# A change to a kernel

A Trainium2 kernel in Tile. Each change is traced through the code before it is run; then its result is given, and at the end why.

## The inputs

From the reference program:

~~~python
D_MODEL = 1024
BATCH = 1
SEQ = 256
DEPTH = 2
D_FF = 2816
HEAD_DIM = 64
N_Q_HEADS = 16
N_KV_HEADS = 2
Q_PER_KV = N_Q_HEADS // N_KV_HEADS
ATTN_WIDTH = N_Q_HEADS * HEAD_DIM
KV_WIDTH = N_KV_HEADS * HEAD_DIM
WINDOW = 128
ATTN_BLOCK = 128
SGU_CHUNK = 128
SGU_GROUPS = 8
SGU_GROUP_CH = 128
SGU_WIDTH = SGU_GROUPS * SGU_GROUP_CH
IN_SPLIT_SIZES = (ATTN_WIDTH, KV_WIDTH, KV_WIDTH, SGU_WIDTH, SGU_WIDTH, D_MODEL, D_MODEL)
IN_WIDTH = sum(IN_SPLIT_SIZES)
IN_SPLIT_POINTS = tuple(int(p) for p in np.cumsum(IN_SPLIT_SIZES)[:-1])
RMS_EPS = 1e-6
LN_EPS = 1e-5
MASK_VALUE = -1e30
N_MEM = 256
MIX_WIDTH = D_MODEL
N_GROUPS = 4
GROUP_WIDTH = MIX_WIDTH // N_GROUPS
CONF_WIDTH = 31
HG_HEADS = 4
HG_DK = GROUP_WIDTH // HG_HEADS
HG_DV = GROUP_WIDTH // HG_HEADS
HG_CHUNK = 64
SC_WIDTH = 3
MLA_HEADS = 4
MLA_NOPE = 64
MLA_ROPE = 32
MLA_V = GROUP_WIDTH // MLA_HEADS
MLA_Q_LORA = 256
MLA_KV_LORA = 128
ROPE_BASE = 10000.0
Q_BLOCK = 128
XA_HEADS = 4
XA_HEAD_DIM = 64
def setup_inputs(seed=0):
    out = dict(first_inputs(seed))
    for name, value in second_inputs(seed + 1).items():
        if name != "x":
            out[name + "_2"] = value
    return out
def setup_inputs(seed=0):
    import zlib
    import numpy as np
    out = dict(_drawn_inputs(seed))
    spreads = {}
    factors = {'attn_sinks': 3.644,
     'sgu_ln_g': 2.894,
     'sgu_ln_b': 7.043,
     'g_mix_2': 4.994,
     'a_dw_b_2': 8.0,
     'a_ln_g_2': 8.0,
     'a_ln_b_2': 8.0,
     'h_onorm_g_2': 8.0,
     'c_dw_b_2': 8.0,
     'm_qa_g_2': 8.0,
     'm_kva_g_2': 8.0,
     'm_qn_g_2': 8.0,
     'm_kn_g_2': 8.0,
     'g_branch_2': 8.0,
     'g_xq_2': 8.0,
     'g_mem_2': 8.0,
     'x_qn_g_2': 8.0,
     'x_kn_g_2': 8.0,
     'g_ffn_2': 8.0}
    for name, (base, spread) in spreads.items():
        noise = np.random.default_rng([zlib.crc32(name.encode()), seed]).standard_normal(out[name].shape)
        drawn = base * np.exp(spread * noise) if base else spread * noise
        out[name] = __import__('jax').numpy.asarray(drawn.astype(out[name].dtype))
    for name, factor in factors.items():
        out[name] = (out[name] * factor).astype(out[name].dtype)
    return out
~~~

## The kernel

This version passes the check below. Parts that the changes do not touch are left out, as marked.

~~~python
from contextlib import ExitStack
import numpy as np
import concourse.bass as bass
import concourse.tile as tile
from concourse import mybir
F32 = mybir.dt.float32
F32R = mybir.dt.float32r
I32 = mybir.dt.int32
U8 = mybir.dt.uint8
AF = mybir.ActivationFunctionType
ALU = mybir.AluOpType
AX = mybir.AxisListType
P = 128
DEPTH = 2
ADD, SUB, MUL, MAX = ALU.add, ALU.subtract, ALU.mult, ALU.max
# ... lines 16 to 21 left out
def _consts():
    i = np.arange(P)
    ident = np.eye(P, dtype=np.float32)
# ... lines 25 to 27 left out
    ones = np.ones((P, P), np.float32)
    c00 = (np.eye(P) - 1.0 / 256).astype(np.float32)
    c01 = np.full((P, P), -1.0 / 256, np.float32)
    sel = np.zeros((P, 16), np.float32)
# ... lines 32 to 38 left out
    sel[64:, 6] = np.tile(inv, 4)
# ... lines 40 to 57 left out
SW = np.concatenate([np.arange(16, 32), np.arange(16)])
AH = np.concatenate([np.concatenate([np.arange(64) + 64 * c, np.arange(64) + 64 * (8 + c)]) for c in range(8)])
def layout(**inp):
    A = {k: np.asarray(v) for k, v in inp.items()}
    D = {}
# ... lines 63 to 96 left out
    pv = []
    for l in range(DEPTH):
# ... lines 99 to 103 left out
        D[f"xwkv_{l}"] = np.stack(_tiles(A["x_wkv_2"][l], [hk, hk + 64], 8))
        D[f"xwo_{l}"] = np.concatenate(_tiles(A["x_wo_2"][l], c4, 2), axis=1)
        D[f"fw1_{l}"] = np.stack(_tiles(A["f_w13_2"][l], ff, 8))
        D[f"fw2_{l}"] = np.stack(_tiles(A["f_w2_2"][l], c4, 22))
        e = lambda n: A[n + "_2"][l]
        rope = lambda g: np.concatenate([g, g[64 + SW]])
        taps = lambda w: np.concatenate([w[:, :P].T, w[:, P:].T], axis=1)
        pv.append(np.concatenate([_cols(v) for v in (
            e("g_mix"), e("a_ln_g"), e("a_ln_b"), e("a_dw_b"), e("h_onorm_g"), e("c_dw_b"), e("m_qa_g"), e("m_kva_g"),
# ... lines 113 to 118 stand in the diff
    def __init__(self, tc, ctx, I, out, dbg=None):
        self.tc, self.nc, self.I, self.O, self.dbg = tc, tc.nc, I, out, dbg
        nc = tc.nc
        self.V, self.S, self.G, self.T = nc.vector, nc.scalar, nc.gpsimd, nc.tensor
        pool = lambda n, b, **k: ctx.enter_context(tc.tile_pool(name=n, bufs=b, **k))
        self.cp = pool("const", 1)
        self.wr = pool("wraw", 3)
        self.wh = pool("whi", 4)
        self.wl = pool("wlo", 4)
        self.u2 = pool("u2", 26)
# ... lines 129 to 135 stand in the diff
        return self.u2.tile(list(shape), dt, tag="u2", name="u2")
    def quad(self, dt=F32, shape=(P, 4, 256)):
        return self.u4.tile(list(shape), dt, tag="u4", name="u4")
    def tmp(self, shape=(P, 512)):
        return self.tp.tile(list(shape), F32, tag="t", name="t")
    def aux(self, shape):
        return self.ax.tile(list(shape), F32, tag="ax", name="ax")
    def sm(self, n, tag):
        return self.sp.tile([P, n], F32, tag=tag, name=tag)
    def consts(self):
        nc, I = self.nc, self.I
        cf = self.cp.tile([P, 6 * P + 16], F32, name="cf")
        nc.sync.dma_start(out=cf, in_=I["cf"][:, :6 * P + 16])
        self.ident, self.s_le_t, self.cmask, self.ones, self.c00, self.c01 = (
            cf[:, i * P:(i + 1) * P] for i in range(6))
        self.sel = lambda i, n=1: cf[:, 6 * P + i:6 * P + i + n]
# ... lines 152 to 160 left out
        pv = self.cp.tile([P, DEPTH * NPV1], F32, name="pv1")
# ... lines 162 to 171 left out
    def pvec(self, l, name, c, half=False):
        o = l * NPV1 + PV1[name] + c
        return (self.hp1 if half else self.pv1)[:, o:o + 1]
    def wload(self, src, n):
        raw = self.wr.tile([P, 2048], F32, tag="wr", name="wr")
        self.nc.sync.dma_start(out=raw[:, :n], in_=src)
        parts = []
        for o in range(0, n, 1024):
            m = min(1024, n - o)
            hi = self.wh.tile([P, 1024], F32R, tag="wh", name="wh")
# ... lines 182 to 191 left out
    def mm3(self, out, a, b, start, stop):
        T = self.T
        T.matmul(out, a[0], b[0], start=start, stop=False, skip_group_check=True)
        T.matmul(out, a[0], b[1], start=False, stop=False, skip_group_check=True)
        T.matmul(out, a[1], b[0], start=False, stop=stop, skip_group_check=True)
    def gemm(self, srcs, ks, x, width=256):
        ps = self.mm.tile([P, width // P, 256], F32, tag="mm", name="mm")
        nk = ks[-1][1]
        for src, (k0, k1) in zip(srcs, ks):
            w = self.wload(src, (k1 - k0) * width)
            for k in range(k0, k1):
                for m in range(width // P):
                    self.mm3(ps[:, m, :], w((k - k0) * width + m * P, P), x(k), k == 0 and m == 0, k == nk - 1)
        return ps
    def gemm_tok(self, src, nk, x, width=256):
        ps = self.mm.tile([P, 2, width], F32, tag="mm", name="mm")
        w = self.wload(src, nk * width)
        for k in range(nk):
            for b in range(2):
                xb = tuple(a[:, b * P:(b + 1) * P] for a in x(k))
                self.mm3(ps[:, b, :], xb, w(k * width, width), k == 0 and b == 0, k == nk - 1)
        return ps
    def split(self, src, g=None, dst=None):
        u = dst() if dst else self.unit(F32R, (P, 2, 256))
        hi, lo = u[:, 0, :], u[:, 1, :]
        if g is None:
            self.S.copy(hi, src)
            self.V.tensor_tensor(lo, src, hi.bitcast(F32), SUB)
        else:
            self.S.activation(hi, src, AF.Copy, scale=g)
            self.V.scalar_tensor_tensor(lo, src, g, hi.bitcast(F32), MUL, SUB)
        return hi, lo
    def pairs(self):
        free = []
        def get():
            if not free:
                t = self.quad(F32R, (P, 2, 2, 256))
# ... lines 229 to 238 stand in the diff
            if n <= 2:
                for i in range(n):
                    c = slice(i, i + 1)
                    V.scalar_tensor_tensor(out[:, c], q[:, c], u[:, c], q[:, c], MUL, MUL)
            else:
                V.tensor_tensor(out, q, u, MUL)
                V.tensor_tensor(out, out, q, MUL)
        vsq(h, z, v, False)
        V.scalar_tensor_tensor(h, h, -10.0 / 3, h, ADD, MUL)
        V.scalar_tensor_tensor(z, h, 5.0, z, ADD, MUL)
        vsq(h, z, w, True)
        V.scalar_tensor_tensor(y, h, 0.5625, z, ADD, MUL)
        return y
    def ssq_tok(self, sqs):
        ps = self.aux([P, 2])
        for i, q in enumerate(sqs):
            for b in range(2):
                self.T.matmul(ps[:, b:b + 1], q[:, b * P:(b + 1) * P], self.ones[:, 0:1],
                              start=i == 0 and b == 0, stop=i == len(sqs) - 1, skip_group_check=True)
        return ps
    def rowb(self, r):
        ps = self.aux([P, 256])
# ... lines 261 to 263 left out
    def rowb_sb(self, r):
        ps = self.rowb(r)
        t = self.rp.tile([P, 256], F32, tag="rb", name="rb")
        self.S.copy(t, ps)
        return t
    def add_sq(self, a, sq):
        if a is None:
            return sq
        t = self.tmp()
        self.G.tensor_tensor(t, a, sq, ADD)
        return t
    def fold(self, a):
        t = self.tmp((P, 256))
        self.G.tensor_tensor(t, a[:, :256], a[:, 256:], ADD)
        return t
    def square(self, src):
# ... lines 280 to 296 stand in the diff
        rb = self.rowb(r)
        old, self.xs = self.xs, [None] * 4
        def update(c):
            j, h = divmod(c, 2)
            if h == 0:
                self.xs[j] = self.unit(F32, (P, 2, 256))
            t = self.tmp((P, 256))
            self.V.scalar_tensor_tensor(t, ys[j][:, h, :], gcol(c), rb, MUL, MUL)
            self.G.tensor_tensor(self.xs[j][:, h, :], old[j][:, h, :], t, ADD)
        return update
    def y_evac(self, ps):
        y = self.unit(F32, (P, 2, 256))
        sq = self.square(ps)
        self.V.tensor_copy(y, ps)
        return y, sq
    def scale_evac(self, ps, rb):
        t = self.tmp((P, 2, 256))
        self.V.tensor_tensor(t, ps, rb[:, None, :].to_broadcast([P, 2, 256]), MUL)
        return t
# ... lines 316 to 321 stand in the diff
            self.S.activation(s, t[:, 0, :], AF.Silu)
            p = self.tmp((P, 256))
            self.G.tensor_tensor(p, s, t[:, 1, :], MUL)
            acts.append(self.split(p, dst=room))
        for m in range(4):
            ks = [(0, 8), (8, 16), (16, 22)]
# ... lines 328 to 337 stand in the diff
        for h in range(2):
            k = slice(h * 64, h * 64 + 64)
            pa = self.aux([P, 3, P])
            T.matmul(pa[:, 0, :], qc[k, 0:P], kT[k, 0:P], start=True, stop=True)
            T.matmul(pa[:, 1:3, :], qc[k, P:256], kT[k, :], start=True, stop=True)
            V.tensor_tensor(s[:, h, :], pa[:, 0, :], self.cmask, ADD)
            S.copy(s[:, 2 + h, :], pa[:, 1, :])
            V.copy_predicated(s[:, 2 + h, :], self.cm, pa[:, 2, :])
        o = l * 32 + c * 4
        m, nm, den, es = self.sm(4, "am"), self.sm(4, "an"), self.sm(4, "ad"), self.sm(4, "ae")
# ... lines 348 to 351 left out
        for i in range(4):
            S.activation(p[:, i, :], s[:, i, :], AF.Exp, bias=nm[:, i:i + 1], scale=0.125,
                         accum_out=den[:, i:i + 1])
# ... lines 355 to 360 left out
        pt = self.aux([P, 4, P])
        for i in range(4):
            T.transpose(pt[:, i, :], p[:, i, :], self.ident)
        t = self.ap_.tile([P, 3, 2, P], F32, tag="pt", name="pt")
# ... lines 365 to 367 left out
        po = self.aux([P, 256])
        for h in range(2):
            k = slice(h * 64, h * 64 + 64)
            T.matmul(po[k, 0:P], vb[:, 0, k], t[:, 0, h, :], start=True, stop=True)
            T.matmul(po[k, P:256], vb[:, 1, k], t[:, 1, h, :], start=True, stop=False)
            T.matmul(po[k, P:256], vb[:, 0, k], t[:, 2, h, :], start=False, stop=True)
        return self.split(po, dst=room)
    def mix1(self, l):
        V, S, T, G, I = self.V, self.S, self.T, self.G, self.I
        wt, bs = self.quad(F32, (P, 8, P)), self.quad(F32, (P, 8, P))
# ... lines 378 to 384 stand in the diff
        for j in range(4):
            ps = self.gemm([win[j]], K8, x)
            u = self.unit(F32, (P, 2, 256))
            V.tensor_tensor(u, ps, rb[:, None, :].to_broadcast([P, 2, 256]), MUL)
            q += [u[:, 0, :], u[:, 1, :]]
        ps = self.gemm([win[4]], K8, x)
        kv = self.unit(F32, (P, 2, 256))
        V.tensor_tensor(kv, ps, rb[:, None, :].to_broadcast([P, 2, 256]), MUL)
        pv = self.aux([P, 2, P])
        for b in range(2):
            T.transpose(pv[:, b, :], kv[:, 1, b * P:(b + 1) * P], self.ident)
        vb = self.ap_.tile([P, 2, P], F32, tag="vb", name="vb", bufs=1)
# ... lines 397 to 404 left out
        gates, ya, room = [], [], self.pairs()
# ... lines 406 to 413 left out
        for j in range(4):
            ps = self.gemm_tok(win[13 + j], 8, x)
            for b in range(2):
                S.activation(vg[b][j // 2][:, (j % 2) * 256:(j % 2) * 256 + 256], ps[:, b, :], AF.Gelu,
                             scale=r[:, b:b + 1])
        for b in range(2):
            st = self.sm(12, "st")
# ... lines 421 to 424 left out
            rs = self.rstd(mv[:, 1:2], 1, 1.0, 1e-5)
# ... lines 426 to 451 left out
        mg, room = [], self.pairs()
        half = self.cp_half
# ... lines 454 to 461 left out
        ev = [self.y_evac(self.gemm([I[f"wo_{l}"][j]], K8, lambda k: mg[k])) for j in range(4)]
        self.update = self.post_norm([e[0] for e in ev], [e[1] for e in ev], lambda c: self.pvec(l, "mp", c))
    def p2(self, l, name, c=0, n=1):
        o = l * NPV2 + PV2[name] + c
        return self.pv2[:, o:o + n]
    def rope_tables(self):
        V = self.V
        R = slice(64, 128)
# ... lines 470 to 486 left out
        t = self.cp.tile([P, 256], F32, name="rope")
        self.S.activation(t[R], a[R], AF.Sin)
        V.tensor_scalar(t[R], t[R], self.sel(8)[R], None, MUL)
        self.rope = t
    def lower_bounds(self):
        V = self.V
# ... lines 493 to 497 left out
        self.S.activation(e0, e0, AF.Exp)
        self.S.activation(e1, e1, AF.Exp)
        V.tensor_tensor(e0, e0, e1, ADD)
        V.reciprocal(e0, e0)
        V.tensor_tensor(e1, e1, e0, MUL)
        t = self.cp.tile([P, 12], F32, name="lb")
        V.tensor_scalar(t[:, 0:4], e1, 0.5, 0.5, MUL, ADD)
# ... lines 505 to 584 stand in the diff
            t = self.tmp((P, 256))
            self.V.scalar_tensor_tensor(t, y[:, c, :], self.p2(l, "gb", 2 * i + c), rb, MUL, MUL)
            out.append(self.split(t))
        return out
    def hgrn(self, l, qs, th, v):
        V, S, T, G = self.V, self.S, self.T, self.G
        u = lambda: self.unit(F32, (P, 2, 256))
# ... lines 592 to 628 left out
        tok = lambda a, n: slice(a, a + n)
        row = lambda h: slice(h * 64, h * 64 + 64)
        acc = self.hp.tile([P, 2, 4, 32], F32, tag="acc", name="acc")
        def small(i, km, qm):
# ... lines 633 to 649 left out
        diag = [self.unit(F32, (P, 4, P)) for h in range(2)]
        off = [self.unit(F32, (P, 2, 2, P)) for h in range(2)]
# ... lines 652 to 654 left out
        for m in (32, 64):
            step(m // 2)
            for h in range(2):
                ps = self.aux([P, 4, m])
                for i in range(P // m):
                    p0, t0 = i * m, (i ^ 1) * m
                    kt, qt = (kb, qb) if i & 1 else (kf, qf)
                    for c in range(2):
                        for b in range(2):
                            T.matmul(ps[p0:p0 + m, c * 2 + b, :], kt[row(h), c, tok(b * P + p0, m)],
                                     qt[row(h), c, tok(b * P + t0, m)], start=True, stop=True)
                for i in range(P // m):
                    p0, t0 = i * m, (i ^ 1) * m
                    S.copy(diag[h][p0:p0 + m, :, t0:t0 + m], ps[p0:p0 + m])
        step(64)
        for h in range(2):
            ps = self.aux([P, 2, 2, P])
            for c in range(2):
# ... lines 673 to 686 stand in the diff
            a = self.mp.tile([P, 256], F32, tag=f"cv{n}{c}", name="cv")
            self.V.tensor_scalar(a, h[:, c, 0:256], w(c * n), b(c), MUL, ADD)
            for k in range(1, n):
                if False:
                    t = self.tp.tile([P, 256], F32, tag="cvp", name="cvp", bufs=3)
                    self.S.activation(t, h[:, c, k:k + 256], AF.Copy, scale=w(c * n + k))
                    self.G.tensor_tensor(a, a, t, ADD)
                else:
# ... lines 695 to 730 stand in the diff
        g = lambda j: self.gemm([w[j]], [(0, 8)], x)
        cat = [None] * 4
        f2 = lambda t: t.rearrange("p a b -> p (a b)")
        rbc = rb[:, None, :].to_broadcast([P, 2, 256])
        ha = self.unit(F32, (P, 2, 256))
        V.tensor_tensor(ha, g(0), rbc, MUL)
        t = self.scale_evac(g(1), rb)
        S.activation(t, t, AF.Tanh, scale=0.5)
        hpad = self.mp.tile([P, 2, 286], F32, tag="hpad", name="hpad")
        G.memset(hpad[:, :, 0:15], 0.0)
# ... lines 741 to 747 stand in the diff
            h = self.unit(F32, (P, 2, 256))
            S.activation(h, t, AF.Tanh, scale=0.5)
            th.append(h)
        qps = g(6)
        qsb = self.unit(F32, (P, 2, 256))
        S.copy(f2(qsb), f2(qps))
        ps = self.gemm_tok(w[7], 8, x)
# ... lines 755 to 763 stand in the diff
        cpad = self.mp.tile([P, 2, 258], F32, tag="cpad", name="cpad")
        G.memset(cpad[:, :, 0:1], 0.0)
        G.memset(cpad[:, :, 257:258], 0.0)
        G.tensor_tensor(cpad[:, :, 1:257], t, rbc, MUL)
# ... lines 768 to 791 stand in the diff
            T.matmul(pc[:, c, :], self.c00, ca[c], start=True, stop=False)
            T.matmul(pc[:, c, :], self.c01, ca[1 - c], start=False, stop=True)
        sq = self.square(pc)
        xc = self.tmp((P, 2, 256))
        V.tensor_copy(xc, pc)
        ra = self.rstd(self.ssq_tok([sq[:, 0:256], sq[:, 256:512]]), 2, 1.0 / 256, 1e-6)
        rba = self.rowb(ra)
        ya = self.unit(F32, (P, 2, 256))
        for c in range(2):
            t = self.tmp((P, 256))
            V.scalar_tensor_tensor(t, xc[:, c, :], self.p2(l, "alg", c), rba, MUL, MUL)
            V.tensor_scalar(t, t, self.p2(l, "alb", c), None, ADD)
# ... lines 804 to 815 stand in the diff
        xq = [self.split(cq[:, c, :], self.p2(l, "qa", c)) for c in range(2)]
        sqk = self.square(ck)
        xk = [self.split(ck[:, 0, :], self.p2(l, "kva"))]
        R, R2, H = slice(64, 96), slice(96, 128), slice(64, 128)
        krr = self.unit(F32, (P, 2, 256))
        V.scalar_tensor_tensor(krr[H, 0, :], ck[H, 1, :], self.p2(l, "kn")[H], self.rope[H], MUL, MUL)
        V.tensor_copy(krr[R, 1, :], krr[R2, 0, :])
        V.tensor_tensor(krr[R, 1, :], krr[R, 0, :], krr[R, 1, :], ADD)
        V.tensor_copy(krr[R2, 1, :], krr[R, 1, :])
        st = self.aux([P, 8])
        for b in range(2):
            t = slice(b * P, b * P + P)
            t2 = slice(256 + b * P, 256 + b * P + P)
# ... lines 829 to 843 stand in the diff
            qps = self.aux([P, 2, 256])
# ... lines 845 to 851 stand in the diff
            for h in range(2):
                self.mm3(kps[:, h, :], wk((2 * c + h) * P, P), xk[0], h == 0, True)
            S.copy(f2(kh[0:64, 2 * c:2 * c + 2, :]), f2(kps[0:64]))
            S.activation(f2(skh[:, 2 * c:2 * c + 2, :]), f2(kps), AF.Square)
        pv = self.aux([P, 2, 256])
        for b in range(2):
# ... lines 858 to 866 stand in the diff
            for h in range(4):
# ... lines 868 to 906 stand in the diff
            xn = self.unit(F32, (P, 2, 256))
            self.V.tensor_tensor(xn, ps, self.xs[j], ADD)
            new.append(xn)
# ... lines 910 to 925 stand in the diff
            ps = self.mm.tile([P, 2, 256], F32, tag="mm", name="mm")
            for k in range(2):
                for m in range(2):
                    self.mm3(ps[:, m, :], w(j * 512 + k * 256 + m * P, P), o[k], k == 0 and m == 0, k == 1)
# ... lines 930 to 936 stand in the diff
        hf = self.cp.tile([P, 1], F32, name="half")
        self.V.memset(hf, 0.5)
# ... lines 939 to 944 stand in the diff
            self.xs.append(u)
        self.rope_tables()
        self.lower_bounds()
        if stop != 10:
            with self.tc.tile_pool(name="attn", bufs=2) as self.ap_:
                for l in range(DEPTH):
# ... lines 951 to 953 left out
                    if stop == l:
                        for c in range(8):
                            self.update(c)
# ... lines 957 to 962 stand in the diff
                    self.ffn2(l)
        for j in range(4):
            self.nc.sync.dma_start(out=self.O[:, j * 512:(j + 1) * 512],
                                   in_=self.xs[j].rearrange("p a b -> p (a b)"))
def kernel(**inputs):
# ... lines 968 to 971 left out
    I = {k: nc.dram_tensor(k, a.shape, mybir.dt.from_np(a.dtype), kind="ExternalInput").ap() for k, a in arrays.items()}
# ... lines 973 to 978 left out
~~~

## The check

Each version is built for the chip and then run in the instruction-level simulator with its race detector on. The run must end, and the outputs must be finite and agree with the reference within bounds. A version can fail by a data race, a semaphore race, a deadlock, NaN or inf, wrong values, a read of memory that it has not written, or a refusal by the build. The simulator fills memory that was never written with NaN and refuses most reads of bytes that still belong to an earlier tile. Tile gives a tile its slot at its first write; tiles of one tag take their slots in the order in which the code first writes them, while other ready work may be reordered; a deadlock over slots is found when the kernel is built.

## Change 1, to the kernel above

~~~diff
--- before.py
+++ after.py
@@ -113,6 +113,7 @@
             e("g_branch"), e("g_xq"), e("g_mem"), e("g_ffn"), np.tile(e("x_qn_g"), 2), np.tile(e("x_kn_g"), 2),
             rope(e("m_qn_g")), rope(e("m_kn_g")), np.concatenate([e("m_kn_g")[:64], np.ones(64, np.float32)]))] + [taps(e("a_dw_w")), taps(e("c_dw_w"))]
             + [_cols(A["h_gamma_2"][:, d].reshape(-1)) for d in range(2)], axis=1))
+    D["onorm"] = A["h_onorm_g_2"]
     D["pv2"] = np.ascontiguousarray(np.concatenate(pv, axis=1))
     return D
 class Net:
@@ -129,7 +130,7 @@
         self.u4 = pool("u4", 11)
         self.tp = pool("tmp", 5)
         self.rp = pool("rowb", 4)
-        self.sp = pool("small", 4)
+        self.sp = pool("small", 3)
         self.mm = pool("psmm", 3, space=bass.MemoryType.PSUM)
         self.ax = pool("psax", 5, space=bass.MemoryType.PSUM)
     def unit(self, dt=F32, shape=(P, 512)):
@@ -229,10 +230,13 @@
                 free.extend([t[:, 0], t[:, 1]])
             return free.pop(0)
         return get
-    def rstd(self, src, n, scale, eps):
+    def rstd(self, src, n, scale=None, eps=None):
         V = self.V
-        v, w, z, h, y = (self.sm(n, f"{t}{n}") for t in "vwzhy")
-        V.tensor_scalar(v, src, scale, eps, MUL, ADD)
+        w, z, h, y = (self.sm(n, f"{t}{n}") for t in "wzhy")
+        v = src
+        if scale is not None:
+            v = self.sm(n, f"v{n}")
+            V.tensor_scalar(v, src, scale, eps, MUL, ADD)
         V.tensor_scalar(z.bitcast(I32), v.bitcast(I32), -0.5, float(0x5F3759DF), MUL, ADD)
         V.tensor_scalar(w, v, -27.0 / 1024, None, MUL)
         def vsq(out, q, u, last):
@@ -280,17 +284,25 @@
         sq = self.tmp()
         self.S.activation(sq, src.rearrange("p a b -> p (a b)"), AF.Square)
         return sq
+    def sum_sq(self):
+        a = None
+        for j in range(4):
+            a = self.add_sq(a, self.square(self.xs[j]))
+        return self.ssq_tok([self.fold(a)])
+    def eps_of(self, st):
+        e = self.sm(2, "eD")
+        self.V.tensor_scalar(e, st, 1e-6 / 1024, 1e-12, MUL, ADD)
+        return e
     def pre_norm(self, gcol, update=None):
-        x, a = [], None
+        x = []
         for j in range(4):
             for c in (2 * j, 2 * j + 1):
                 if update:
                     update(c)
                 x.append(self.split(self.xs[j][:, c % 2, :], gcol(c)))
-        for j in range(4):
-            a = self.add_sq(a, self.square(self.xs[j]))
-        r = self.rstd(self.ssq_tok([self.fold(a)]), 2, 1.0 / 1024, 1e-6)
-        return (lambda k: x[k]), r, self.rowb_sb(r)
+        st = self.sum_sq()
+        r = self.rstd(st, 2, 1.0 / 1024, 1e-6)
+        return (lambda k: x[k]), r, self.rowb_sb(r), st
     def post_norm(self, ys, sqs, gcol):
         a = self.add_sq(self.add_sq(sqs[0], sqs[1]), sqs[2])
         r = self.rstd(self.ssq_tok([self.fold(a), sqs[3][:, :256], sqs[3][:, 256:]]), 2, 1.0 / 1024, 1e-6)
@@ -316,6 +328,8 @@
     def ffn(self, w1, w2, x, rb):
         acts, room = [], self.pairs()
         for j in range(22):
+            if j == 10 and self.rm is None:
+                self.mem_stat()
             ps = self.gemm([w1[j]], [(0, 8)], x)
             t = self.scale_evac(ps, rb)
             s = self.tmp((P, 256))
@@ -328,10 +342,15 @@
             srcs = [w2[m][:, a * 256:b * 256] for a, b in ks]
             yield self.gemm(srcs, ks, lambda k: acts[k])
     def ffn1(self, l, n):
-        x, r, rb = self.pre_norm(lambda c: self.pvec(l, f"f{n}g", c), self.update)
-        ev = [self.y_evac(ps) for ps in self.ffn(self.I[f"f{n}w1_{l}"], self.I[f"f{n}w2_{l}"], x, rb)]
+        x, r, rb, st = self.pre_norm(lambda c: self.pvec(l, f"f{n}g", c), self.update)
+        ev, fill = [], self.fill()
+        for j, ps in enumerate(self.ffn(self.I[f"f{n}w1_{l}"], self.I[f"f{n}w2_{l}"], x, rb)):
+            ev.append(self.y_evac(ps))
+            if j == 2:
+                fill()
         self.update = self.post_norm([e[0] for e in ev], [e[1] for e in ev],
                                      lambda c: self.pvec(l, f"f{n}p", c, True))
+        fill()
     def attn_chunk(self, l, c, qc, kT, vb, room):
         V, S, T = self.V, self.S, self.T
         s = self.ap_.tile([P, 4, P], F32, tag="s", name="s")
@@ -378,7 +397,7 @@
         self.nc.sync.dma_start(out=wt.rearrange("p a b -> p (a b)"), in_=I[f"sguw_{l}"])
         self.nc.sync.dma_start(out=bs.rearrange("p a b -> p (a b)"), in_=I[f"sgub_{l}"].partition_broadcast(P))
         G.tensor_tensor(wt, wt, self.s_le_t[:, None, :].to_broadcast([P, 8, P]), MUL)
-        x, r, rb = self.pre_norm(lambda c: self.pvec(l, "mg", c), self.update)
+        x, r, rb, st = self.pre_norm(lambda c: self.pvec(l, "mg", c), self.update)
         win = I[f"win_{l}"]
         K8 = [(0, 8)]
         q = []
@@ -505,80 +524,75 @@
         V.tensor_scalar(t[:, 4:8], e1, -0.5, 0.5, MUL, ADD)
         V.tensor_scalar(t[:, 8:12], e1, 0.5, -0.5, MUL, ADD)
         self.lb = t
-    def scaled_rstd(self, ps, n, scale, eps, s, s2):
-        v = self.sm(n, f"w{n}")
-        self.V.scalar_tensor_tensor(v, ps, scale, s2, MUL, MUL)
-        r = self.rstd(v, n, 1.0, eps)
-        o = self.sm(n, f"o{n}")
-        self.V.tensor_tensor(o, r, s, MUL)
-        return o
-    def row_of(self, out, r, heads=None):
+    def row_of(self, out, r):
         if r.shape[1] == 1:
             r = r.to_broadcast([P, P])
         self.T.transpose(out, r, self.ident)
-    def head_norm(self, ps, sc, sc2):
-        V, S, T = self.V, self.S, self.T
+    def head_rstd(self, ps, e):
         sq = self.tmp((P, 2, 256))
-        S.activation(sq, ps, AF.Square)
+        self.S.activation(sq, ps, AF.Square)
         st = self.aux([P, 8])
         for c in range(2):
             for b in range(2):
-                T.matmul(st[:, (b * 2 + c) * 2:(b * 2 + c) * 2 + 2], sq[:, c, b * P:(b + 1) * P], self.sel(3, 2),
-                         start=True, stop=True)
+                self.T.matmul(st[:, (b * 2 + c) * 2:(b * 2 + c) * 2 + 2], sq[:, c, b * P:(b + 1) * P],
+                              self.sel(3, 2), start=True, stop=True)
         v = self.sm(8, "hv")
-        V.tensor_scalar(v, st, 1.0 / 64, None, MUL)
-        for b in range(2):
-            V.tensor_scalar(v[:, b * 4:b * 4 + 4], v[:, b * 4:b * 4 + 4], sc2[:, b:b + 1], None, MUL)
-        r = self.rstd(v, 8, 1.0, 1e-6)
-        for b in range(2):
-            V.tensor_scalar(r[:, b * 4:b * 4 + 4], r[:, b * 4:b * 4 + 4], sc[:, b:b + 1], None, MUL)
-        rx = self.tmp((P, 8, 64))
-        V.tensor_copy(rx, r[:, :, None].to_broadcast([P, 8, 64]))
-        rx = rx.rearrange("p a b -> p (a b)")
-        rb = self.aux([P, 2, 256])
+        h4 = lambda t: t.rearrange("p (b h) -> p b h", b=2)
+        self.V.scalar_tensor_tensor(h4(v), h4(st), 1.0 / 64, e[:, :, None].to_broadcast([P, 2, 4]), MUL, ADD)
+        return self.rstd(v, 8)
+    def attend(self, q, k, v, scale, rq):
+        V, S, T = self.V, self.S, self.T
+        sc, nsc, den = self.sm(8, "tq"), self.sm(8, "tn"), self.sm(8, "td")
+        V.tensor_scalar(sc, rq, scale, None, MUL)
+        V.tensor_scalar(nsc, rq, -scale, None, MUL)
+        bh = lambda t: t.rearrange("p (b h) -> p b h", b=2)
+        po = self.aux([P, 2, 256])
+        out = self.unit(F32, (P, 2, 256))
+        for h in range(4):
+            ps = self.aux([P, 2, 256])
+            for b in range(2):
+                T.matmul(ps[:, b, :], q(h)[:, b * P:(b + 1) * P], k(h), start=True, stop=True)
+            m = self.sm(2, "tm")
+            V.tensor_reduce(m, ps, AX.X, MAX)
+            V.tensor_tensor(m, m, bh(nsc)[:, :, h], MUL)
+            p = self.unit(F32, (P, 2, 256))
+            for b in range(2):
+                o = b * 4 + h
+                S.activation(p[:, b, :], ps[:, b, :], AF.Exp, bias=m[:, b:b + 1], scale=sc[:, o:o + 1],
+                             accum_out=den[:, o:o + 1])
+            pt = self.aux([P, 2, 2, P])
+            for j in range(2):
+                for b in range(2):
+                    T.transpose(pt[:, j, b, :], p[:, b, j * P:(j + 1) * P], self.ident)
+            t = self.unit(F32, (P, 2, 2, P))
+            f4 = lambda t: t.rearrange("p j b t -> p (j b t)")
+            (S.copy if h & 1 else V.tensor_copy)(f4(t), f4(pt))
+            for b in range(2):
+                for j in range(2):
+                    T.matmul(po[:, b, h * 64:h * 64 + 64], t[:, j, b, :], v[:, j, h * 64:h * 64 + 64],
+                             start=h == 0 and b == 0 and j == 0, stop=j == 1, skip_group_check=True)
+        V.reciprocal(den, den)
+        f8 = lambda t: t.rearrange("p b (h d) -> p (b h) d", h=4)
+        V.tensor_tensor(f8(out), f8(po), den[:, :, None].to_broadcast([P, 8, 64]), MUL)
+        return out
+    def untok(self, t, g=lambda c: None):
+        ps = self.aux([P, 2, 256])
+        out = []
         for c in range(2):
             for b in range(2):
-                self.row_of(rb[:, c, b * P:(b + 1) * P], rx[:, (b * 2 + c) * P:(b * 2 + c + 1) * P])
-        rs = self.tmp((P, 2, 256))
-        S.copy(rs, rb)
-        return rs
-    def attend(self, q, k, v, scale):
-        V, S, T = self.V, self.S, self.T
-        for c in range(2):
-            po = self.aux([P, 256])
-            for h in range(2):
-                ps = self.aux([P, 2, 256])
-                for b in range(2):
-                    T.matmul(ps[:, b, :], q(2 * c + h)[:, b * P:(b + 1) * P], k(2 * c + h), start=True, stop=True)
-                m, den = self.sm(2, "tm"), self.sm(2, "td")
-                V.tensor_reduce(m, ps, AX.X, MAX)
-                V.tensor_scalar(m, m, -scale, None, MUL)
-                p = self.unit(F32, (P, 2, 256))
-                for b in range(2):
-                    S.activation(p[:, b, :], ps[:, b, :], AF.Exp, bias=m[:, b:b + 1], scale=scale,
-                                 accum_out=den[:, b:b + 1])
-                V.reciprocal(den, den)
-                for b in range(2):
-                    V.tensor_scalar(p[:, b, :], p[:, b, :], den[:, b:b + 1], None, MUL)
-                pt = self.aux([P, 2, 2, P])
-                for j in range(2):
-                    for b in range(2):
-                        T.transpose(pt[:, j, b, :], p[:, b, j * P:(j + 1) * P], self.ident)
-                t = self.unit(F32, (P, 2, 256))
-                S.copy(t.rearrange("p j t -> p (j t)"), pt.rearrange("p j b t -> p (j b t)"))
-                o = (2 * c + h) * 64
-                for j in range(2):
-                    T.matmul(po[h * 64:h * 64 + 64, :], v[:, j, o:o + 64], t[:, j, :], start=j == 0, stop=j == 1)
-            yield po
-    def group_norm(self, l, i, y, sc=None, sc2=None, half=False):
+                self.T.transpose(ps[:, c, b * P:(b + 1) * P], t[:, b, c * P:(c + 1) * P], self.ident)
+            out.append(self.split(ps[:, c, :], g(c)))
+        return out
+    def group_norm(self, l, i, y, e=None):
         sq = self.tmp((P, 2, 256))
         self.S.activation(sq, y, AF.Square)
         st = self.ssq_tok([sq[:, 0, :], sq[:, 1, :]])
-        if half:
-            r = self.rstd(st, 2, 0.25 / 256, 1e-6)
-            self.V.tensor_scalar(r, r, 0.5, None, MUL)
+        if e is None:
+            r = self.rstd(st, 2, 1.0 / 256, 4e-6)
         else:
-            r = self.scaled_rstd(st, 2, 1.0 / 256, 1e-6, sc, sc2)
+            v = self.sm(2, "gv")
+            self.V.scalar_tensor_tensor(v, st, 1.0 / 256, e, MUL, ADD)
+            r = self.rstd(v, 2)
         rb = self.rowb(r)
         out = []
         for c in range(2):
@@ -673,14 +687,16 @@
                 T.matmul(ps[:, c, 0, :], kf[row(h), c, 0:P], qf[row(h), c, P:256], start=True, stop=True)
                 T.matmul(ps[:, c, 1, :], kb[row(h), c, P:256], qb[row(h), c, 0:P], start=True, stop=True)
             S.copy(off[h].rearrange("p a b t -> p (a b t)"), ps.rearrange("p a b t -> p (a b t)"))
-        for c in range(2):
-            po = self.aux([P, 256])
-            for h in range(2):
-                o = tok((2 * c + h) * 64, 64)
-                for b in range(2):
-                    T.matmul(po[row(h), b * P:(b + 1) * P], v[:, b, o], diag[h][:, c * 2 + b, :], start=True, stop=False)
-                    T.matmul(po[row(h), b * P:(b + 1) * P], v[:, 1 - b, o], off[h][:, c, 1 - b, :], start=False, stop=True)
-            yield po
+        po = self.aux([P, 2, 256])
+        for b in range(2):
+            for c in range(2):
+                for h in range(2):
+                    o = tok((2 * c + h) * 64, 64)
+                    T.matmul(po[:, b, o], diag[h][:, c * 2 + b, :], v[:, b, o], start=b == c == h == 0, stop=False,
+                             skip_group_check=True)
+                    T.matmul(po[:, b, o], off[h][:, c, 1 - b, :], v[:, 1 - b, o], start=False, stop=True,
+                             skip_group_check=True)
+        return po
     def conv(self, h, w, n, b):
         out = []
         for c in range(2):
@@ -695,36 +711,54 @@
                     self.V.scalar_tensor_tensor(a, h[:, c, k:k + 256], w(c * n + k), a, MUL, ADD)
             out.append(a)
         return out
-    def mem_kv(self, l):
+    def mem_load(self):
+        ms = [self.unit(F32, (P, 2, 256)) for j in range(4)]
+        for j in range(4):
+            self.nc.sync.dma_start(out=ms[j].rearrange("p a b -> p (a b)"), in_=self.I["mem"][:, j * 512:j * 512 + 512])
+        return ms
+    def mem_stat(self):
+        V, a = self.V, None
+        for m in self.mem_load():
+            a = self.add_sq(a, self.square(m))
+        st = self.ssq_tok([self.fold(a)])
+        self.rm, self.em = self.cp.tile([P, 2], F32, name="rm"), self.cp.tile([P, 2], F32, name="em")
+        V.tensor_scalar(self.em, st, 1e-6 / 1024, 1e-12, MUL, ADD)
+        V.tensor_copy(self.rm, self.rstd(st, 2, 1.0 / 1024, 1e-6))
+    def mem_part(self, l, i):
         V, S, T = self.V, self.S, self.T
-        ms = [self.quad(), self.quad()]
-        for i in range(2):
-            self.nc.sync.dma_start(out=ms[i].rearrange("p a b -> p (a b)"),
-                                   in_=self.I["mem"][:, i * 1024:i * 1024 + 1024])
-        if l == 0:
-            a = None
-            for j in range(4):
-                a = self.add_sq(a, self.square(ms[j // 2][:, (j % 2) * 2:(j % 2) * 2 + 2, :]))
-            r = self.rstd(self.ssq_tok([self.fold(a)]), 2, 1.0 / 1024, 1e-6)
-            self.rm = self.cp.tile([P, 4], F32, name="rm")
-            V.tensor_copy(self.rm[:, 0:2], r)
-            V.tensor_tensor(self.rm[:, 2:4], r, r, MUL)
-        xm = [self.split(ms[c // 4][:, c % 4, :], self.p2(l, "gmem", c)) for c in range(8)]
-        w = self.I[f"xwkv_{l}"]
-        ps = self.gemm([w[0]], [(0, 8)], lambda k: xm[k])
-        rs = self.head_norm(ps, self.rm[:, 0:2], self.rm[:, 2:4])
-        kx = self.cp.tile([P, 2, 256], F32, tag="kx", name="kx")
-        V.scalar_tensor_tensor(kx, ps, self.p2(l, "xkn"), rs, MUL, MUL)
-        ps = self.gemm_tok(w[1], 8, lambda k: xm[k])
-        vx = self.cp.tile([P, 2, 256], F32, tag="vx", name="vx")
-        for b in range(2):
-            S.activation(vx[:, b, :], ps[:, b, :], AF.Copy, scale=self.rm[:, b:b + 1])
-        return kx, vx
+        ms = self.mem_load()
+        xm = [self.split(ms[c // 2][:, c % 2, :], self.p2(l, "gmem", c)) for c in range(8)]
+        w = self.I[f"xwkv_{l}"][i]
+        t = self.cp.tile([P, 2, 256], F32, tag=f"mem{l}{i}", name="mem")
+        self.mem[l, i] = t
+        yield
+        if i:
+            ps = self.gemm_tok(w, 8, lambda k: xm[k])
+            for b in range(2):
+                S.activation(t[:, b, :], ps[:, b, :], AF.Copy, scale=self.rm[:, b:b + 1])
+        else:
+            ps = self.gemm([w], [(0, 8)], lambda k: xm[k])
+            S.copy(t, ps)
+            r = self.head_rstd(ps, self.em)
+            rx = self.tmp((P, 8, 64))
+            V.tensor_copy(rx, r[:, :, None].to_broadcast([P, 8, 64]))
+            rx = rx.rearrange("p a b -> p (a b)")
+            rb = self.aux([P, 2, 256])
+            for c in range(2):
+                for b in range(2):
+                    self.row_of(rb[:, c, b * P:(b + 1) * P], rx[:, (b * 2 + c) * P:(b * 2 + c + 1) * P])
+            g = self.sm(1, "kg")
+            V.tensor_tensor(g, self.p2(l, "xkn"), self.p2(l, "xqn"), MUL)
+            V.scalar_tensor_tensor(t, t, g, rb, MUL, MUL)
+        yield
+    def fill(self):
+        g = next(self.parts, None)
+        return (lambda: next(g)) if g else (lambda: None)
     def mix2(self, l):
         V, S, T, G, I = self.V, self.S, self.T, self.G, self.I
-        x, r, rb = self.pre_norm(lambda c: self.p2(l, "gm", c), self.update)
+        x, r, rb, st = self.pre_norm(lambda c: self.p2(l, "gm", c), self.update)
         self.update = None
-        r2 = self.sm(2, "r2")
+        r2, eD = self.sm(2, "r2"), self.eps_of(st)
         V.tensor_tensor(r2, r, r, MUL)
         self.lo_pool = True
         w = I[f"w2in_{l}"]
@@ -741,7 +775,7 @@
         G.memset(hpad[:, :, 271:286], 0.0)
         V.scalar_tensor_tensor(ha, t, 1.0, ha, ADD, MUL)
         V.tensor_scalar(hpad[:, :, 15:271], ha, 0.5, None, MUL)
-        yd = self.latent(l, g(2), g(3), r, r2)
+        yd = self.latent(l, g(2), g(3), r, r2, eD)
         th = []
         for j in range(2):
             t = self.scale_evac(g(4 + j), rb)
@@ -755,9 +789,14 @@
         vb = self.unit(F32, (P, 2, 256))
         for b in range(2):
             S.activation(vb[:, b, :], ps[:, b, :], AF.Copy, scale=r[:, b:b + 1])
+        po = self.hgrn(l, qsb, th, vb)
+        f8 = lambda t: t.rearrange("p b (h d) -> p (b h) d", h=4)
+        on = self.mp.tile([P, 256], F32, tag="on", name="on")
+        self.nc.sync.dma_start(out=on, in_=I["onorm"][l:l + 1, :].partition_broadcast(P))
+        so = self.tmp((P, 2, 256))
+        S.activation(so, po, AF.Square)
         yo = self.unit(F32, (P, 2, 256))
-        for c, po in enumerate(self.hgrn(l, qsb, th, vb)):
-            S.copy(yo[:, c, :], po)
+        V.tensor_tensor(yo, po, on[:, None, :].to_broadcast([P, 2, 256]), MUL)
         gc = self.scale_evac(g(8), rb)
         t = self.tmp((P, 2, 256))
         V.tensor_tensor(t, gc, g(9), MUL)
@@ -768,24 +807,46 @@
         ps = g(10)
         gbs = self.unit(F32, (P, 2, 256))
         S.copy(f2(gbs), f2(ps))
-        sg = self.scale_evac(g(11), rb)
+        ps = self.gemm_tok(w[11], 8, x)
         t = self.tmp((P, 2, 256))
-        S.activation(t, sg, AF.Tanh, scale=0.5)
-        gs = self.unit(F32, (P, 2, 256))
-        V.scalar_tensor_tensor(gs, t, 1.0, sg, ADD, MUL)
-        rs = self.head_norm(yo, r, r2)
+        rh = self.sm(2, "rh")
+        V.tensor_scalar(rh, r, 0.5, None, MUL)
+        for b in range(2):
+            S.activation(t[:, b, :], ps[:, b, :], AF.Tanh, scale=rh[:, b:b + 1])
+        gs = self.tmp((P, 2, 256))
+        V.scalar_tensor_tensor(gs, t, 1.0, ps, ADD, MUL)
         yb = self.unit(F32, (P, 2, 256))
-        for c in range(2):
-            t = self.tmp((P, 256))
-            V.scalar_tensor_tensor(t, yo[:, c, :], self.p2(l, "on", c), rs[:, c, :], MUL, MUL)
-            G.tensor_tensor(yb[:, c, :], t, gs[:, c, :], MUL)
-        cat[1] = self.group_norm(l, 1, yb, half=True)
-        cat[3] = self.group_norm(l, 3, yd, self.ones[:, 0:2], self.ones[:, 0:2])
+        G.tensor_tensor(yb, yo, gs, MUL)
+        sp = self.tmp((P, 2, 256))
+        S.activation(sp, yb, AF.Square)
+        s8, p8, rc, ms, fb, p2, e4 = (self.sm(n, t) for n, t in (
+            (8, "bs"), (8, "bp"), (8, "br"), (10, "bm"), (8, "bf"), (2, "bq"), (2, "be")))
+        bh = lambda t: t.rearrange("p (b h) -> p b h", b=2)
+        V.tensor_reduce(s8, f8(so), AX.X, ADD)
+        V.scalar_tensor_tensor(bh(ms[:, 0:8]), bh(s8), 1.0 / 64, eD[:, :, None].to_broadcast([P, 2, 4]), MUL, ADD)
+        V.reciprocal(rc, ms[:, 0:8])
+        V.tensor_scalar(e4, eD, 4.0, None, MUL)
+        V.tensor_reduce(p8, f8(sp), AX.X, ADD)
+        V.tensor_tensor(p8, p8, rc, MUL)
+        V.tensor_reduce(p2, bh(p8), AX.X, ADD)
+        V.scalar_tensor_tensor(ms[:, 8:10], p2, 1.0 / 256, e4, MUL, ADD)
+        y = self.rstd(ms, 10)
+        V.tensor_tensor(bh(fb), bh(y[:, 0:8]), y[:, 8:10, None].to_broadcast([P, 2, 4]), MUL)
+        V.tensor_tensor(f8(yb), f8(yb), fb[:, :, None].to_broadcast([P, 8, 64]), MUL)
+        cat[1] = self.untok(yb, lambda c: self.p2(l, "gb", 2 + c))
+        sd = self.sm(2, "sd")
+        t = self.tmp((P, 2, 256))
+        for b in range(2):
+            S.activation(t[:, b, :], yd[:, b, :], AF.Square, accum_out=sd[:, b:b + 1])
+        rd = self.rstd(sd, 2, 1.0 / 256, 1e-6)
+        for b in range(2):
+            V.tensor_scalar(yd[:, b, :], yd[:, b, :], rd[:, b:b + 1], None, MUL)
+        cat[3] = self.untok(yd, lambda c: self.p2(l, "gb", 6 + c))
         cc = self.conv(cpad, lambda i: self.p2(l, "cdw", i), 3, lambda c: self.p2(l, "cdb", c))
         yc = self.unit(F32, (P, 2, 256))
         for c in range(2):
             G.tensor_tensor(yc[:, c, :], cc[c], gbs[:, c, :], MUL)
-        cat[2] = self.group_norm(l, 2, yc, r, r2)
+        cat[2] = self.group_norm(l, 2, yc, eD)
         ca = self.conv(hpad, lambda i: self.p2(l, "adw", i), 31, lambda c: self.p2(l, "adb", c))
         pc = self.aux([P, 2, 256])
         for c in range(2):
@@ -804,12 +865,12 @@
             t2 = self.tmp((P, 256))
             S.activation(t2, t, AF.Tanh, scale=0.5)
             V.scalar_tensor_tensor(ya[:, c, :], t2, 1.0, t, ADD, MUL)
-        cat[0] = self.group_norm(l, 0, ya, half=True)
+        cat[0] = self.group_norm(l, 0, ya)
         order = [2, 3, 6, 7, 4, 5, 0, 1]
         xs = [cat[k // 2][k % 2] for k in order]
         self.residual([self.gemm([I[f"w2o_{l}"][j]], [(0, 8)], lambda k: xs[k]) for j in range(4)])
         self.lo_pool = False
-    def latent(self, l, cq, ck, r, r2):
+    def latent(self, l, cq, ck, r, r2, eD):
         V, S, T, G, I = self.V, self.S, self.T, self.G, self.I
         f2 = lambda t: t.rearrange("p a b -> p (a b)")
         sqq = self.square(cq)
@@ -829,15 +890,17 @@
             for o, q, s in ((b, [sqq[:, t], sqq[:, t2]], 0), (2 + b, [sqk[:, t]], 1), (4 + b, [sqk[:, t2]], 2)):
                 for i, a in enumerate(q):
                     T.matmul(st[:, o:o + 1], a, self.sel(s), start=i == 0, stop=i == len(q) - 1)
-        rr, rr2, s6 = self.sm(4, "rr"), self.sm(4, "rr2"), self.sm(6, "s6")
-        for i in range(3):
-            V.tensor_tensor(s6[:, 2 * i:2 * i + 2], st[:, 2 * i:2 * i + 2], r2, MUL)
-        y = self.rstd(s6[:, 0:4], 4, 1.0, 1e-6)
-        for i in range(2):
-            V.tensor_tensor(rr[:, 2 * i:2 * i + 2], y[:, 2 * i:2 * i + 2], r, MUL)
-        V.tensor_tensor(rr2, rr, rr, MUL)
+        dd, ms, kr2 = self.sm(4, "dd"), self.sm(18, "ms"), self.sm(2, "kr2")
+        bh = lambda t: t.rearrange("p (b h) -> p b h", b=2)
+        bc4 = lambda t: t[:, :, None].to_broadcast([P, 2, 4])
+        V.tensor_tensor(bh(dd), bh(st[:, 0:4]), eD[:, None, :].to_broadcast([P, 2, 2]), ADD)
+        V.tensor_tensor(ms[:, 16:18], dd[:, 2:4], r2, MUL)
+        V.tensor_tensor(kr2, st[:, 4:6], ms[:, 16:18], MUL)
+        V.tensor_scalar(dd, dd, 1e-6, None, MUL)
+        V.scalar_tensor_tensor(kr2, kr2, 1.0 / 96, dd[:, 2:4], MUL, ADD)
         wq = self.wload(I[f"wuq_{l}"], 1024)
         wk = self.wload(I[f"wukv_{l}"], 512)
+        bc = lambda t, n, h: t[:, None, :].to_broadcast([n, h, 256])
         qh, sqh, kh, skh = (self.quad() for _ in range(4))
         G.tensor_copy(kh[H], krr[H, 1, None, :].to_broadcast([64, 4, 256]))
         for c in range(2):
@@ -845,7 +908,8 @@
             for h in range(2):
                 for k in range(2):
                     self.mm3(qps[:, h, :], wq(k * 512 + (2 * c + h) * P, P), xq[k], k == 0 and h == 0, k == 1)
-            S.copy(f2(qh[:, 2 * c:2 * c + 2, :]), f2(qps))
+            S.activation(f2(qh[:, 2 * c:2 * c + 2, :]), f2(qps), AF.Copy, scale=self.p2(l, "qn"))
+            V.tensor_tensor(qh[H, 2 * c:2 * c + 2, :], qh[H, 2 * c:2 * c + 2, :], bc(self.rope[H], 64, 2), MUL)
             S.activation(f2(sqh[:, 2 * c:2 * c + 2, :]), f2(qps), AF.Square)
         for c in range(2):
             kps = self.aux([P, 2, 256])
@@ -858,9 +922,6 @@
             xb = tuple(a[:, b * P:(b + 1) * P] for a in xk[0])
             wv = tuple(a.rearrange("p (h d) -> p h d", d=P)[:, :, 64:] for a in wk(0, 512))
             self.mm3(pv[:, b, :], xb, wv, b == 0, True)
-        vd = self.unit(F32, (P, 2, 256))
-        for b in range(2):
-            S.activation(vd[:, b, :], pv[:, b, :], AF.Copy, scale=rr[:, 2 + b:3 + b])
         st = self.aux([P, 16])
         for b in range(2):
             t = slice(b * P, b * P + P)
@@ -868,39 +929,28 @@
                 o = b * 4 + h
                 T.matmul(st[:, o:o + 1], sqh[:, h, t], self.sel(5), start=True, stop=True)
                 T.matmul(st[:, 8 + o:9 + o], skh[:, h, t], self.sel(3), start=True, stop=True)
-        ms = self.sm(16, "ms")
-        for b in range(2):
-            V.tensor_scalar(ms[:, b * 4:b * 4 + 4], st[:, b * 4:b * 4 + 4], rr2[:, b:b + 1], None, MUL)
-            V.tensor_scalar(ms[:, 8 + b * 4:12 + b * 4], st[:, 8 + b * 4:12 + b * 4], rr2[:, 2 + b:3 + b],
-                            s6[:, 4 + b:5 + b], MUL, ADD)
-        y = self.rstd(ms, 16, 1.0 / 96, 1e-6)
-        rq = self.sm(8, "rq")
+        V.scalar_tensor_tensor(bh(ms[:, 0:8]), bh(st[:, 0:8]), 1.0 / 96, bc4(dd[:, 0:2]), MUL, ADD)
+        V.scalar_tensor_tensor(bh(ms[:, 8:16]), bh(st[:, 8:16]), 1.0 / 96, bc4(kr2), MUL, ADD)
+        y = self.rstd(ms, 18)
+        rrk, sg, rkr = self.sm(2, "rrk"), self.sm(2, "sg"), self.sm(8, "rkr")
+        V.tensor_tensor(rrk, y[:, 16:18], r, MUL)
+        V.tensor_tensor(sg, y[:, 16:18], ms[:, 16:18], MUL)
+        V.tensor_tensor(bh(rkr), bh(y[:, 8:16]), bc4(sg), MUL)
+        vd = self.unit(F32, (P, 2, 256))
+        for b in range(2):
+            S.activation(vd[:, b, :], pv[:, b, :], AF.Copy, scale=rrk[:, b:b + 1])
         rk = self.hp.tile([P, 8, 2, 64], F32, tag="rk", name="rk")
-        for b in range(2):
-            V.tensor_scalar(rq[:, b * 4:b * 4 + 4], y[:, b * 4:b * 4 + 4], rr[:, b:b + 1], None, MUL)
-            for i, s in enumerate((rr[:, 2 + b:3 + b], r[:, b:b + 1])):
-                V.tensor_scalar(rk[:, b * 4:b * 4 + 4, i, :], y[:, 8 + b * 4:12 + b * 4, None].to_broadcast([P, 4, 64]),
-                                s, None, MUL)
-        bc = lambda t, n, h: t[:, None, :].to_broadcast([n, h, 256])
+        for i, t in enumerate((y[:, 8:16, None], rkr[:, :, None])):
+            V.tensor_copy(rk[:, :, i, :], t.to_broadcast([P, 8, 64]))
         for c in range(2):
             hs = slice(2 * c, 2 * c + 2)
             ps = self.aux([P, 2, 256])
             for h in range(2):
                 for b in range(2):
                     o = b * 4 + 2 * c + h
-                    self.row_of(ps[:, h, b * P:(b + 1) * P], rq[:, o:o + 1])
-            V.scalar_tensor_tensor(f2(qh[:, hs, :]), f2(qh[:, hs, :]), self.p2(l, "qn"), f2(ps), MUL, MUL)
-            V.tensor_tensor(qh[H, hs, :], qh[H, hs, :], bc(self.rope[H], 64, 2), MUL)
-            ps = self.aux([P, 2, 256])
-            for h in range(2):
-                for b in range(2):
-                    o = b * 4 + 2 * c + h
                     self.row_of(ps[:, h, b * P:(b + 1) * P], rk[:, o].rearrange("p a b -> p (a b)"))
             V.scalar_tensor_tensor(f2(kh[:, hs, :]), f2(kh[:, hs, :]), self.p2(l, "kn1"), f2(ps), MUL, MUL)
-        yd = self.unit(F32, (P, 2, 256))
-        for c, po in enumerate(self.attend(lambda h: qh[:, h, :], lambda h: kh[:, h, :], vd, 96 ** -0.5)):
-            S.copy(yd[:, c, :], po)
-        return yd
+        return self.attend(lambda h: qh[:, h, :], lambda h: kh[:, h, :], vd, 96 ** -0.5, y[:, 0:8])
     def residual(self, pss):
         new = []
         for j, ps in enumerate(pss):
@@ -910,16 +960,17 @@
         self.xs = new
     def cross(self, l):
         V, S, T, I = self.V, self.S, self.T, self.I
-        x, r, rb = self.pre_norm(lambda c: self.p2(l, "gxq", c))
-        r2 = self.sm(2, "r2")
-        V.tensor_tensor(r2, r, r, MUL)
-        ps = self.gemm([I[f"xwq_{l}"]], [(0, 8)], x)
-        rs = self.head_norm(ps, r, r2)
+        x = []
+        for c in range(8):
+            x.append(self.split(self.xs[c // 2][:, c % 2, :], self.p2(l, "gxq", c)))
+        eD = self.eps_of(self.sum_sq())
+        ps = self.gemm([I[f"xwq_{l}"]], [(0, 8)], lambda k: x[k])
         qx = self.unit(F32, (P, 2, 256))
-        V.scalar_tensor_tensor(qx, ps, self.p2(l, "xqn"), rs, MUL, MUL)
-        kx, vx = self.mem_kv(l)
+        V.tensor_copy(qx, ps)
+        rq = self.head_rstd(ps, eD)
+        kx, vx = self.mem[l, 0], self.mem[l, 1]
         hd = lambda t: (lambda h: t[(h % 2) * 64:(h % 2) * 64 + 64, h // 2, :])
-        o = [self.split(po) for po in self.attend(hd(qx), hd(kx), vx, 0.125)]
+        o = self.untok(self.attend(hd(qx), hd(kx), vx, 0.125, rq))
         w = self.wload(I[f"xwo_{l}"], 2048)
         pss = []
         for j in range(4):
@@ -930,7 +981,7 @@
             pss.append(ps)
         self.residual(pss)
     def ffn2(self, l):
-        x, r, rb = self.pre_norm(lambda c: self.p2(l, "gff", c))
+        x, r, rb, st = self.pre_norm(lambda c: self.p2(l, "gff", c))
         self.residual(self.ffn(self.I[f"fw1_{l}"], self.I[f"fw2_{l}"], x, rb))
     def run(self, stop=None):
         self.consts()
@@ -939,6 +990,8 @@
         self.cp_half = hf
         self.lo_pool = False
         self.xs, self.update = [], None
+        self.rm, self.mem = None, {}
+        self.parts = (self.mem_part(l, i) for l in range(DEPTH) for i in range(2))
         for j in range(4):
             u = self.unit(F32, (P, 2, 256))
             self.nc.sync.dma_start(out=u.rearrange("p a b -> p (a b)"), in_=self.I["x"][:, j * 512:(j + 1) * 512])
@@ -957,6 +1010,10 @@
                         break
         if stop in (None, 10):
             with self.tc.tile_pool(name="pads", bufs=1) as self.mp, self.tc.tile_pool(name="hgrn", bufs=1) as self.hp:
+                if self.rm is None:
+                    self.mem_stat()
+                for g in self.parts:
+                    next(g), next(g)
                 for l in range(DEPTH):
                     self.mix2(l)
                     self.cross(l)
~~~

### Trace

1. Hunks, in order.
- `layout` adds DRAM input `onorm`.
- Pool `small` goes from 4 to 3 slots per tag.
- `rstd` may take a finished variance as `v`.
- `sum_sq` and `eps_of` (tag `eD`) are new, and `pre_norm` also returns `st`.
- `ffn` calls `mem_stat` at j == 10, and `ffn1` calls `fill` twice.
- `scaled_rstd` and `head_norm` go; `head_rstd`, a new `attend`, and `untok` come. `group_norm` takes `e`.
- `hgrn` returns one token-major bank.
- `mem_kv` becomes `mem_load`, `mem_stat` and `mem_part`, with `const` tiles `rm`, `em`, `mem{l}{i}`.
- `mix2`, `latent` and `cross` are rewritten around `eD`; `run` sets `rm`, `mem`, `parts` and drains the parts.

2. Does `eD` replace the old scaling? The old form is ps·r·rsqrt(r²·m + 1e-6), equal to ps·rsqrt(m + 1e-6/r²). With 1/r² = ss/1024 + 1e-6, the added term is ss·1e-6/1024 + 1e-12, which is exactly `1e-6 / 1024, 1e-12, MUL, ADD`. The halved group norm becomes y·rsqrt(m + 4e-6), matching `1.0 / 256, 4e-6`.

3. Latent algebra. `dd` is m + eD for columns (q b0, q b1, k b0, k b1); `eD[:, None, :]` repeats over the first of the two axes, so b matches. `ms[16:18]` = dd_k·r2 = r2·m_k + 1e-6, the old argument of the kv rstd. `dd` is scaled by 1e-6 only after that read. For k, dividing the old variance by rr_k² gives st/96 + st5·r2·dd/96 + 1e-6·dd, of which `kr2` holds the last two terms. The nope scale is y; the rope scale is y·sqrt(r2·dd), which is `sg` = y16·ms16. `rk` index 0 is y, index 1 is `rkr`. All agree. All 18 columns of `ms` are written before `rstd(ms, 18)`: 16 to 17 first, then 0 to 7 and 8 to 15.

4. `attend`. `po` is one bank, [P, 2, 256]. The first matmul, h=b=j=0, has `start`; h=0, b=0, j=1 adds. For h=0, b=1, j=0 the columns 256 to 319 have clear bits, so flags 0 overwrites, and j=1 adds. At h=3, b=1 the same holds on columns 448 to 511. The Trainium skill's PSUM page allows exactly this: `first_mm` only on the first matmul of a bank, other groups on disjoint columns. Output covers 128 partitions, so every quadrant is cleared. Aux tiles live per head are `po`, `ps`, `pt`: three of five.

5. Softmax scaling. `m` [P, 2] times `bh(nsc)[:, :, h]` [P, 2] gives -scale·rq·max, with rq positive. `o = b * 4 + h` agrees with `head_rstd`, whose column is b·4 + 2c + half, and with `hd`, which maps h to half h%2 and c = h//2. `den` columns are all written by eight activations before `reciprocal`. Even and odd heads of `cross` use different row tiles; are they in one bank at once? Each head has its own `ps`, so no.

6. `hgrn`. The operands swap: lhsT `diag` [s, t], rhs v[s, 64] gives [t, 64] at feature (2c+h)·64. `start=b == c == h == 0` is true once, at the first trip; the matching `off` matmul adds to the same columns. At b=1, c=1, h=1 the columns 448 to 511 are fresh. Correct.

7. Branch 1 in `mix2`. `yo` = po·on, `gs` = (1+tanh(r·g/2))·g without r, so the true branch is A·r/2. Its norm is A·rsqrt(mean A² + 4·eD), and `e4` is that. mean A² is the sum over heads of p8·rc / 256. `fb` is y_h·y of columns 8 and 9. Correct. `gs` and `yo` each have one PSUM input, legal for VectorE; the GpSimd `yb` product reads `yo` and `gs`, both SBUF.

8. Can `so` in the five-slot `tmp` tag block `sp`? After `so` come gc, t, t, gs, then `sp`. The reduction of `so` needs neither `sp` nor a later ScalarE result, so even if `sp` had to take that slot, VectorE reaches the reduction and frees it. No cycle.

9. Does three slots in `small` starve a tag? In `mix2`, `r` is the first `y2` tile and is last read at `rh`; `latent` uses n=18, so no printed `y2` comes between. Then `rd`, group 2, `ra` and group 0 are short-lived. `eD` has one tile per call. `am`, `an`, `ad`, `ae` are per chunk. Part of `hgrn` is in left-out lines, not guessed at.

10. Units around `fill`. At j == 10, x holds 8, xs 4 and memory 4, so 16 of 26. At the first `fill`: xs 4, ev 3, ms 4, xm 8 make 19, with ev's last making 20; x's 8 are last read by w1 gemms issued earlier, so they free without help from later work. The four `sq` tiles in `tmp` stay until `post_norm`; the first half of `mem_part` takes no `tmp`. The second half runs after it, with the update's `rb` bank held and `st` and `rb` beside it: three of five.

11. Who writes `rm` and `em` before use? `mem_stat` at j == 10 of the first ffn, before the first `fill` at w2's j == 2; `run` covers the other path. Each part is advanced twice, and its second step ends at the last `yield`, so no StopIteration. `mem[l, i]` is filled before `cross`. k carries both `xkn` and `xqn`, so q needs no gain.

12. `untok` transposes token to feature blocks and `split` reads one PSUM input. `cat` entries keep pairs of (hi, lo). `yd` is token-major, so `accum_out` along 256 features per b is right.

13. `on`: `I["onorm"][l:l+1, :].partition_broadcast(P)` into [P, 256]. The two columns of the old `on` vector show width 256. Does a [1, 256] source keep a unit axis after broadcasting? The shape of `sgub` is in left-out lines, so the printed code does not settle it; the element count is 128·256 on both sides.

14. Space: `const` grows from two to four 2 KiB tiles, `on` adds 1 KiB, while `small` loses a quarter of its slots per tag and gains new tags. The total cannot be formed from the printed lines.

15. Forecast: no fault was found. The riskiest new access is the single-bank `po` in `attend` and `hgrn`, closed by `start` on the first matmul alone over disjoint columns. Residual doubt is on the `onorm` broadcast shape and unseen space. The version should pass.

Verdict before the run: it passes the check (chance of passing: 76 in 100).

### Result

The version passed the check.

## Why change 1 passed

A near version deadlocked:

~~~text
DeadlockException: Deadlock detected!
Tile t_2212 (needed by I-2213, InstTensorTensor from kernel.py::277) is waiting for a slot of tag 't' (without tag= or offset=, a tile's tag is its name) of pool 'tmp' (bufs=5); all of that tag's slots are held by t_1863, t_2030, t_2197, t_2208, t_2210.
Tile wh_2782 (needed by I-2784, InstTensorCopy from kernel.py::184) is waiting for a slot of tag 'wh' (without tag= or offset=, a tile's tag is its name) of pool 'whi' (bufs=4); all of that tag's slots are held by wh_2660, wh_2664, wh_2721, wh_2725.
[cut]
~~~

From that version to this one:

~~~diff
--- before.py
+++ after.py
@@ -329,4 +329,6 @@
         acts, room = [], self.pairs()
         for j in range(22):
+            if j == 10 and self.rm is None:
+                self.mem_stat()
             ps = self.gemm([w1[j]], [(0, 8)], x)
             t = self.scale_evac(ps, rb)
@@ -710,17 +712,20 @@
             out.append(a)
         return out
-    def mem_part(self, l, i):
-        V, S, T = self.V, self.S, self.T
+    def mem_load(self):
         ms = [self.unit(F32, (P, 2, 256)) for j in range(4)]
         for j in range(4):
             self.nc.sync.dma_start(out=ms[j].rearrange("p a b -> p (a b)"), in_=self.I["mem"][:, j * 512:j * 512 + 512])
-        if self.rm is None:
-            a = None
-            for j in range(4):
-                a = self.add_sq(a, self.square(ms[j]))
-            st = self.ssq_tok([self.fold(a)])
-            self.rm, self.em = self.cp.tile([P, 2], F32, name="rm"), self.cp.tile([P, 2], F32, name="em")
-            V.tensor_scalar(self.em, st, 1e-6 / 1024, 1e-12, MUL, ADD)
-            V.tensor_copy(self.rm, self.rstd(st, 2, 1.0 / 1024, 1e-6))
+        return ms
+    def mem_stat(self):
+        V, a = self.V, None
+        for m in self.mem_load():
+            a = self.add_sq(a, self.square(m))
+        st = self.ssq_tok([self.fold(a)])
+        self.rm, self.em = self.cp.tile([P, 2], F32, name="rm"), self.cp.tile([P, 2], F32, name="em")
+        V.tensor_scalar(self.em, st, 1e-6 / 1024, 1e-12, MUL, ADD)
+        V.tensor_copy(self.rm, self.rstd(st, 2, 1.0 / 1024, 1e-6))
+    def mem_part(self, l, i):
+        V, S, T = self.V, self.S, self.T
+        ms = self.mem_load()
         xm = [self.split(ms[c // 2][:, c % 2, :], self.p2(l, "gmem", c)) for c in range(8)]
         w = self.I[f"xwkv_{l}"][i]
@@ -1006,4 +1011,6 @@
         if stop in (None, 10):
             with self.tc.tile_pool(name="pads", bufs=1) as self.mp, self.tc.tile_pool(name="hgrn", bufs=1) as self.hp:
+                if self.rm is None:
+                    self.mem_stat()
                 for g in self.parts:
                     next(g), next(g)
~~~

The tight place is the memory statistics, whose squares and sums live in pool `tmp`, tag `t`, with five slots. Each `y_evac` in `ffn1` leaves a square there until `post_norm`, so at `if j == 2:` three are held. The first half of `mem_part` now takes only units. Its squaring has moved to `mem_stat`, called at `if j == 10 and self.rm is None:`. There the earlier trips' `t` and `s` tiles are freed by the product into `p`, and `p` by `split`, without any later step, and `square`, `square`, `add_sq` need three slots.

The near version squared inside `mem_part`, hence at the first `fill()`. Its message lists five holders. t_1863, t_2030 and t_2197 are likely the three `y_evac` squares, and t_2208 and t_2210 the squares of the first two memory tiles. t_2212 is the `add_sq` output (counted through the diff's offsets, line 277 is its `tensor_tensor`) and needs a sixth slot. The last two holders are freed only by that sum; the first three only through the sums in `post_norm`, whose output tiles come later in the same tag and so wait behind t_2212. The `wh` wait is likely a consequence; the message is cut.

The rule comes from the message and the code: when all slots of a tag are held, a tile that must be written before any holder can be released never gets a slot.

The trace in hindsight. Step 10 decided it: "the first half of `mem_part` takes no `tmp`", while the squares stay until `post_norm`. At `j == 2` three of them exist, the fourth following after that `fill()`. At `j == 10` the step counted units (8 + 4 + 4 = 16 of 26) but not `tmp`, where two squares and a sum take three of five. Steps 9, 13 and 14 left doubts on unprinted lines: `hgrn`'s left-out part, the `onorm` broadcast shape and the space total. The build and run settle these for this version in the simulator; no chip run is shown.

To carry over. When work is inserted between a loop's iterations, count the slots of each tag it needs on top of tiles that stay held until after the loop, and check that its first sum can be written before any of them is released.
